# A change to a kernel

A Trainium2 kernel in raw Bass. Each change is traced through the code before it is run; then its result is given, and at the end why.

## The inputs

From the reference program:

~~~python
D_MODEL = 1024
BATCH = 1
SEQ = 256
DEPTH = 2
DEC_BATCH = 8
DEC_SEQ = 4
PAST_LEN = 2048
PAGE_SIZE = 128
N_EVEN = (DEPTH + 1) // 2
N_ODD = DEPTH // 2
CONV_W = 4
EPS = 1e-6
D_RNN = D_MODEL
LRU_BLOCKS = 8
LRU_BW = D_RNN // LRU_BLOCKS
LRU_C = 8.0
D_INNER = 2 * D_MODEL
SSD_HEADDIM = 64
SSD_HEADS = D_INNER // SSD_HEADDIM
SSD_GROUPS = 4
SSD_HPG = SSD_HEADS // SSD_GROUPS
SSD_STATE = 128
SSD_CONV_DIM = D_INNER + 2 * SSD_GROUPS * SSD_STATE
SSD_IN_DIM = D_INNER + SSD_CONV_DIM + SSD_HEADS
SSD_CHUNK = 128
N_MEM = 256
MEM_HEADS = 4
MEM_HD = D_MODEL // MEM_HEADS
D_FF = 2816
N_EXPERTS = 8
TOP_K = 2
D_FF_EXPERT = 3584
kernel_name = 'hybrid_rglru_ssd_memxattn_decode_step'
~~~

The reference program's inputs, by name, type and shape:

~~~text
x_prompt: float32 [1, 256, 1024]
x_sample: float32 [8, 4, 1024]
state_lru_h: float32 [1, 8, 1024]
state_lru_conv: float32 [1, 8, 3, 1024]
state_ssd: float32 [1, 8, 32, 64, 128]
state_ssd_conv: float32 [1, 8, 3, 3072]
cache_mem_k: float32 [2, 8, 256, 4, 256]
cache_mem_v: float32 [2, 8, 256, 4, 256]
mem_prompt: float32 [1, 256, 1024]
norm_mix: float32 [2, 1024]
norm_mem: float32 [2, 1024]
norm_memkv: float32 [2, 1024]
norm_ffn: float32 [2, 1024]
norm_final: float32 [1024]
lru_w_in: float32 [1, 1024, 2048]
lru_conv_w: float32 [1, 4, 1024]
lru_conv_b: float32 [1, 1024]
lru_w_a: float32 [1, 8, 128, 128]
lru_b_a: float32 [1, 1024]
lru_w_x: float32 [1, 8, 128, 128]
lru_b_x: float32 [1, 1024]
lru_lam: float32 [1, 1024]
lru_w_out: float32 [1, 1024, 1024]
ssd_w_in: float32 [1, 1024, 5152]
ssd_conv_w: float32 [1, 4, 3072]
ssd_conv_b: float32 [1, 3072]
ssd_dt_bias: float32 [1, 32]
ssd_a_log: float32 [1, 32]
ssd_d: float32 [1, 32]
ssd_norm_g: float32 [1, 2048]
ssd_w_out: float32 [1, 2048, 1024]
mem_w_q: float32 [2, 1024, 1024]
mem_w_k: float32 [2, 1024, 1024]
mem_w_v: float32 [2, 1024, 1024]
mem_w_o: float32 [2, 1024, 1024]
ffn_w1: float32 [1, 1024, 2816]
ffn_w3: float32 [1, 1024, 2816]
ffn_w2: float32 [1, 2816, 1024]
moe_router: float32 [1, 1024, 8]
moe_w1: float32 [1, 8, 1024, 3584]
moe_w3: float32 [1, 8, 1024, 3584]
moe_w2: float32 [1, 8, 3584, 1024]
~~~

## The kernel

This version passes the check below. Parts that the changes do not touch are left out, as marked.

~~~python
from contextlib import ExitStack
import concourse.bass as bass
from concourse import mybir
F32 = mybir.dt.float32
F32R = mybir.dt.float32r
I32 = mybir.dt.int32
ALU = mybir.AluOpType
ACT = mybir.ActivationFunctionType
AX = mybir.AxisListType
P = 128
D = 1024
KD = D // P
# ... lines 13 to 17 left out
CW = 4
PADW = (SEQ + CW - 1) + NB * (TS + CW - 1)
PS0 = SEQ + CW - 1
DI = 2048
KI = DI // P
NXBC = 24
HEADS = 32
GROUPS = 4
MH = 4
NMEM = 256
FF = 2816
KF = FF // P
NE = 8
ROWS_BLOCKS = 3 * NE + 3
FIRST_BLOCK = (1, NE + 2)
FE = 3584
KFE = FE // P
FB = FE // 512
EPS = 1e-6
NEVER = -2.0 ** 60
CH = 1024
RAW = 7
HL = 7
CPE = 3 * KFE
assert CPE % RAW == 0 and CPE % HL == 0
SMALL = {}
_at = 0
for _name, _n in [("g_mix", 16), ("g_mem", 16), ("g_memkv", 16), ("g_ffn", 16),
                  ("lru_cw", 32), ("lru_cb", 8), ("b_a", 8), ("b_x", 8), ("lam", 8), ("h_prev", 64),
                  ("lru_prev", 192), ("ssd_cw", 96), ("ssd_cb", 24), ("ssd_g", 16), ("ssd_d", 16),
                  ("dt_b", 32), ("a_log", 32), ("router", 64), ("w_dt", 256),
                  ("ident", 128), ("tri", 128), ("tri_s", 32), ("last", 128), ("last_s", 32),
                  ("is_last", 8), ("in_seq", 8), ("ones", 128), ("before", 128),
                  ("lower", 64), ("ebase", 8), ("eps", 1)]:
# ... lines 52 to 58 stand in the diff
        for nb in range(2):
            q += [(("v", l, nb, 0), "act", 3), (("v", l, nb, 1), "act", 1)]
        return q
    def second(q, key):
# ... lines 63 to 73 stand in the diff
        q += [(("scores", l, h), "act", 0) for h in range(MH)]
        for b in range(NB):
            if b == NB // 2:
                q += [(("probs", l, i), "dve", 0) for i in range(4)]
            q += [(("s scores", l, b), "act" if b == NB - 1 else None, 2)]
        q += [(("o", l, j), "dve", 0) for j in range(KD)]
        q += [(("s probs", l), "act", 0)]
        q += [(("s o", l, b), "act" if b == NB - 1 else None, 2) for b in range(NB)]
        return q + [(("s o turn", l), "dve", 0)] + [(("mem out", l, j), "dve", 1) for j in range(KD)]
    p += attention(0)
    up = []
    for f in range(KF):
        up += [(("f1", f), "dve", 1), (("f3", f), "dve", 1)]
    p += second(up, ("norm", 2))
    p += [(("f2", j), "dve", -(-KF * (j + 1) // 8) + KF * j // -8) for j in range(KD)]
    p += [(("norm", 3), "act", 0)] + [(("xbc", c), "act", 1) for c in range(3)] + [("dt t", "act", 0), ("dt", "dve", 0)]
    p += [(("xbc", c), "act", 1) for c in range(3, NXBC)] + [(("z", c), "act", 1) for c in range(KI)]
    for t in range(3):
        p += [(("acs", t), "dve", 0), (("last", t), "dve", 0)]
        p += [(("xt", t, i), "dve", 0) for i in range(4)]
        p += [(("bt", t), "act", 0), (("cb", t), "dve", 0)]
        for hb in range(10):
            if hb < 8:
                p += [(("ab", t, hb), "act", 0)] + [(("state ab", hb), "act", 0)] * (t == 1)
            if hb >= 2:
                p += [(("y", t, hb - 2), "dve", 0)]
        if t < 2:
            p += [(("state", t, g), "act" if t == 0 else "dve", 0) for g in range(GROUPS)]
    p += [("s decay", "act", 0)]
    for b in range(NB):
        p += [(("y off", g, b), "dve" if b == NB - 1 else None, (g + 1) % 2) for g in range(GROUPS)]
        p += [(("s state", b, g), "dve", 0) for g in range(GROUPS)]
    p += [("y off turn", "dve", 0)]
    p += [(("gn", g), "act", 0) for g in range(GROUPS)]
# ... lines 108 to 114 left out
PLAN = plan()
KEY = {key: g for g, (key, _, _) in enumerate(PLAN)}
# ... lines 117 to 124 left out
    at, free = [], {}
# ... lines 126 to 144 left out
def build_program(nc, t):
# ... lines 146 to 148 left out
    FREED, BANK, BEFORE = [], [None] * len(PLAN), [None] * len(PLAN)
    freed_n = {"act": 0, "dve": 0}
    turn = [(b, None) for b in range(8)]
    for g, (key, eng, _) in enumerate(PLAN):
# ... lines 153 to 160 left out
        FREED.append((eng, freed_n[eng]) if eng else None)
    with ExitStack() as ctx:
# ... lines 163 to 166 left out
        def at(name, shape, dtype, offset):
            return nc.alloc_sbuf_tensor_at(name, [P] + shape, dtype, offset=offset, align_bytes=4)
# ... lines 169 to 173 left out
        area = -(-(o_small + NSMALL * 4) // 64) * 64
        SLOT = KD * NT * 4
        S = [area + i * SLOT for i in range(11)]
        tail = S[10] + SLOT
        end = nc.sbuf_usable_end
        raw = at("raw", [RAW, CH], F32, o_raw)
        w_hi = at("w_hi", [HL, CH], F32R, o_hi)
        w_lo = at("w_lo", [HL, CH], F32R, o_lo)
        rest = at("rest", [2 * HL, CH], F32, o_hi)
        x = at("x_res", [KD, NT], F32, o_x)
        small = at("small", [NSMALL], F32, o_small)
        def par(name):
            a, n = SMALL[name]
            return small[:, a:a + n]
        ident, tri, ones = par("ident"), par("tri"), par("ones")
        eps = par("eps")
        h = at("h", [KD, NT], F32, S[0])
        h_hi = at("h_hi", [KD, NT], F32R, S[1])
        h_lo = at("h_lo", [KD, NT], F32R, S[2])
        rt = at("rt", [NT], F32, tail)
        small_t = at("small_t", [NT], F32, tail)
        rs = at("rs", [NT], F32, tail + NT * 4)
        nc8 = at("nc8", [KD], F32, tail + 2 * NT * 4)
        sp = at("sp", [6, 96], F32, tail + 2 * NT * 4 + 64)
        dt_off = tail + 2 * NT * 4 + 64 + 6 * 96 * 4
        dt = at("dt", [3, HEADS], F32, dt_off)
        adt = at("adt", [3, HEADS], F32, dt_off + 384)
        acs = at("acs", [HEADS], F32, dt_off + 768)
        dec = at("dec", [HEADS], F32, dt_off + 896)
        cdec = at("cdec", [HEADS], F32, dt_off + 1024)
        last_dec = at("last_dec", [HEADS], F32, dt_off + 1152)
        assert dt_off + 1280 <= end, (dt_off + 1280, end)
        memx = at("memx", [KD, NMEM], F32, S[5])
# ... lines 207 to 213 stand in the diff
        assert dt_off + 2560 + (NMEM + 2) * 4 <= end
        gate = at("gate", [KD, NT], F32, S[3])
        conv = at("conv", [KD, PADW], F32, S[9])
        conv_t = at("conv_t", [2, PADW], F32, S[8])
        xc = at("xc", [KD, NT], F32, S[5])
        xc_hi = at("xc_hi", [KD, NT], F32R, S[6])
        xc_lo = at("xc_lo", [KD, NT], F32R, S[7])
        rg = at("rg", [KD, NT], F32, S[8])
        ig = at("ig", [KD, NT], F32, S[2])
        decay = at("decay", [KD, NT], F32, S[0])
        expm = at("expm", [KD, NT], F32, S[9])
        tanh = at("tanh", [KD, NT], F32, S[2])
        y_lru = at("y_lru", [KD, NT], F32, S[2])
        hs_t = at("hs_t", [KD, NB], F32, dt_off)
        lru_new_h = at("lru_new_h", [KD, 1 + NB], F32, dt_off + 256)
        lru_new_c = at("lru_new_c", [KD, 3 * (1 + NB)], F32, dt_off + 256 + 320)
        assert dt_off + 576 + 8 * 27 * 4 <= end
        q = at("q", [KD, NT], F32, S[3])
        kt = at("kt", [KD, NMEM], F32, S[4])
        vt = at("vt", [2, D], F32, S[5])
        pr = at("pr", [8, NMEM], F32, S[6])
        prs = at("prs", [NMEM], F32, S[3])
        prt = at("prt", [2, MH, SEQ], F32, S[7])
        qm = at("qm", [NB * 260], F32, S[8])
        pm = at("pm", [2, NB * 132], F32, S[1])
        att_hi = at("att_hi", [KD, NT], F32R, S[9])
        att_lo = at("att_lo", [KD, NT], F32R, S[10])
        so = at("so", [NMEM], F32, S[3] + 4096)
        mx = at("mx", [12], F32, dt_off + 1024)
        nmx = at("nmx", [12], F32, dt_off + 1024 + 64)
        rsum = at("rsum", [12], F32, dt_off + 1152)
        rinv = at("rinv", [12], F32, dt_off + 1216)
        f_hi = at("f_hi", [KF, NT], F32R, S[3])
# ... lines 247 to 321 left out
        ps = ctx.enter_context(nc.psum_tensor("ps", [P, 8, 512], F32))
# ... lines 323 to 328 left out
        kv_out = sem("kv_out")
# ... lines 330 to 333 left out
        lo_done = sem("lo_done")
        full = sem("full")
        act_freed = sem("act_freed")
        dve_freed = sem("dve_freed")
# ... lines 338 to 450 left out
        AHEAD = []
        for g in range(len(PLAN)):
# ... lines 453 to 470 left out
            AHEAD.append(min(ORDER[NEED[g]] + HL - 1, cap))
            assert AHEAD[g] >= ORDER[NEED[g]]
# ... lines 473 to 480 left out
        def bank(g, n=512, rows=P):
# ... lines 482 to 528 left out
        def _(act):
            ptr = [0]
            def hi_upto(n):
                while ptr[0] < min(n, NSPLIT):
                    o = ptr[0]
                    k = CHUNK_OF[o]
                    act.wait_ge(*landing(k))
                    if o >= HL:
                        act.wait_ge(full, max(CHUNK_GROUP[CHUNK_OF[o - HL]], AS_IS_BEFORE.get(o, 0)) + 1)
                    act.activation(w_hi[:, o % HL, :], landing_place(k), ACT.Copy).then_inc(hi_done, 1)
                    ptr[0] += 1
            def ready(key, n=512, rows=P):
                g = KEY[key]
                hi_upto(AHEAD[g])
# ... lines 543 to 551 left out
            def residual(key, gain):
                def wait_tile(j):
                    hi_upto(AHEAD[KEY[key + (j,)]])
                    act.wait_ge(dve_freed, FREED[KEY[key + (j,)]][1])
                squares_and_hi(wait_tile, x, h, h_hi, gain)
# ... lines 557 to 562 left out
            def values(l):
                for nb in range(2):
                    for m in range(2):
                        b = ready(("v", l, nb, m))
                        act.activation(vmem[l][:, m, nb * 512:(nb + 1) * 512], b, ACT.Identity,
                                       scale=rm[:, NMEM + m:NMEM + m + 1]).then_inc(act_freed, 1)
                act.wait_ge(act_freed, FREED[KEY["v", l, 1, 1]][1])
                act.dma_start(t["out_v"][l], vmem[l][:, :, :]).then_inc(kv_out, 16)
# ... lines 571 to 574 left out
            for j in range(KD):
                act.activation(mem_hi[0][:, j, :], memx[:, j, :], ACT.Identity,
                               scale=gains("g_memkv", 0)[:, j:j + 1]).then_inc(hh_done, 1)
                if j == 3:
                    hi_upto(1)
            for j in range(KD):
                act.activation(memsq[:, j, :], memx[:, j, :], ACT.Square).then_inc(sq_done, 1)
            root("mem norm", rmt, NMEM + 2)
            for j in range(KD):
                hi_upto(AHEAD[KEY["k", 0, j]])
                if j < 4:
                    for k in (2 * j, 2 * j + 1):
                        act.activation(mem_hi[1][:, k, :], memx[:, k, :], ACT.Identity,
                                       scale=gains("g_memkv", 1)[:, k:k + 1]).then_inc(hh_done, 1)
                else:
                    act.wait_ge(x_in, 16)
                    squares_and_hi(lambda j: None, x, h, h_hi, gains("g_mix", 0), 2 * j - 8, 2 * j - 6)
            act.wait_ge(dve_freed, FREED[KEY["k", 0, KD - 1]][1])
            act.dma_start(t["out_k"][0], kmem[0][:, :, :]).then_inc(kv_out, 16)
            act.wait_ge(rs_done, 1)
            values(0)
            act.wait_ge(sp_abs, 1)
            act.activation(sp[:, 1, 0:KD], sp[:, 0, 0:KD], ACT.Exp, scale=-1.0).then_inc(sp_exp, 1)
            act.wait_ge(sp_sum, 1)
            act.activation(sp[:, 3, 0:KD], sp[:, 2, 0:KD], ACT.Ln).then_inc(sp_ln, 1)
            root(("norm", 0), rt, NT)
            for j in range(KD):
                hi_upto(AHEAD[KEY["gate", j]])
                act.wait_ge(dve_freed, FREED[KEY["gate", j]][1])
                act.activation(gate[:, j, :], gate[:, j, :], ACT.Gelu_apprx_tanh).then_inc(gelu_done, 1)
            def first_tap(j):
                hi_upto(AHEAD[KEY["xb", j]])
                act.wait_ge(dve_freed, FREED[KEY["xb", j]][1])
                if j >= 2:
                    act.wait_ge(xc_done, j - 1)
                act.activation(conv_t[:, j % 2, 0:PADW - CW + 1], conv[:, j, 0:PADW - CW + 1], ACT.Identity,
                               scale=par("lru_cw")[:, 4 * j:4 * j + 1], bias=par("lru_cb")[:, j:j + 1]) \
                    .then_inc(tap_done, 1)
            first_tap(0)
# ... lines 614 to 622 stand in the diff
            for j in range(KD):
                b = ready(("i", j), NT)
# ... lines 625 to 632 stand in the diff
                            .then_inc(a_done, 1)
                        act.wait_ge(xi_done, k + 1)
                        act.activation(tanh[:, k, :], rg[:, k, :], ACT.Tanh, scale=nc8[:, k:k + 1]) \
                            .then_inc(e2_done, 1)
# ... lines 637 to 644 stand in the diff
                act.activation(xc_hi[:, j, :], y_lru[:, j, :], ACT.Copy).then_inc(yh_done, 1)
            values(1)
            act.wait_ge(kv_out, 64)
            residual(("lru out",), gains("g_mem", 0))
            def attention(l):
                root(("norm", 3 * l + 1), rt, NT)
                hi_upto(AHEAD[KEY["q", l, KD - 1]])
                act.wait_ge(dve_freed, FREED[KEY["q", l, KD - 1]][1])
                act.wait_ge(zero_done, 1 + 3 * l)
                act.activation(own(qm, KD), by_sequence(q[:, :, SEQ:NT]), ACT.Copy).then_inc(sh_done, 1)
                act.wait_ge(kv_in, 32 * (l + 1))
                for hd in range(MH):
                    b = ready(("scores", l, hd))
                    act.wait_ge(max_done, 5 * l + hd + 1)
                    for tt in range(2):
                        k = 2 * hd + tt
                        a = act.activation(pr[:, k, :], b[:, tt * NMEM:(tt + 1) * NMEM], ACT.Exp,
                                           bias=nmx[:, k:k + 1], scale=1.0 / 16, accum_out=rsum[:, k:k + 1])
                    a.then_inc(act_freed, 1)
                b = ready(("s scores", l, NB - 1), NMEM)
                act.wait_ge(max_done, 5 * l + 5)
                act.activation(prs[:, :], b, ACT.Exp, bias=nmx[:, 8:9], scale=1.0 / 16, accum_out=rsum[:, 8:9]) \
                    .then_inc(act_freed, 1)
                for j in range(KD):
                    b = ready(("o", l, j), SEQ)
                    act.activation(att_hi[:, j, 0:SEQ], b, ACT.Copy).then_inc(ah_done, 1)
                b = ready(("s probs", l), NMEM)
                act.wait_ge(zero_done, 2 + 3 * l)
                for m in range(2):
                    a = act.activation(own(pm[:, m, :], MH), by_sequence(
                        b[:, m * P:(m + 1) * P].rearrange("p (h s) -> p h s", h=MH)), ACT.Copy)
                a.then_inc(sh_done, 1)
                act.wait_ge(sh_done, 2 + 3 * l)
                act.nop().then_inc(act_freed, 1)
                b = ready(("s o", l, NB - 1), NMEM)
                act.activation(so[:, :], b, ACT.Copy).then_inc(act_freed, 1)
                b = ready(("s o turn", l), NMEM)
# ... lines 682 to 689 left out
            for f in range(KF):
                hi_upto(AHEAD[KEY["f1", f]])
                act.wait_ge(dve_freed, FREED[KEY["f1", f]][1])
# ... lines 693 to 696 left out
                hi_upto(AHEAD[KEY["f3", f]])
# ... lines 698 to 701 left out
            for j in range(KD):
                act.wait_ge(h_done, j + 1)
                act.activation(h_hi[:, j, :], h[:, j, :], ACT.Copy).then_inc(hh_done, 1)
            def step_sizes():
                few("dt", HEADS)
                hi_upto(AHEAD[KEY["dt"]])
# ... lines 708 to 716 left out
            for c in range(NXBC):
# ... lines 718 to 723 left out
                act.wait_ge(act_freed, FREED[KEY["xbc", c]][1])
# ... lines 725 to 772 left out
            for b_ in range(NB):
                tiles = slice(2 * b_, 2 * b_ + 2)
                hi_upto(AHEAD[KEY["s state", b_, 0]])
                act.wait_ge(yz_done, b_ + 1)
                act.activation(ysq[:, tiles, 0:SEQ], y[:, tiles, 0:SEQ], ACT.Square).then_inc(ysq_done, 1)
            hi_upto(AHEAD[KEY["gn", 0]])
# ... lines 779 to 867 left out
        def _(dve):
# ... lines 869 to 877 left out
            def ready(key, n=512, rows=P):
                g = KEY[key]
                lo_upto(AHEAD[g])
                dve.wait_ge(full, g + 1)
                return bank(g, n, rows)
            def act_read(key):
                lo_upto(AHEAD[KEY[key]])
                dve.wait_ge(act_freed, FREED[KEY[key]][1])
# ... lines 886 to 898 left out
            def residual(key, gain, count=None):
                for j in range(KD):
                    b = ready(key + (j,), NT)
                    dve.tensor_tensor(x[:, j, :], x[:, j, :], b, ALU.add).then_inc(dve_freed, 1)
                    if gain is not None and j:
                        scaled_lo(h_lo, x, gain, h_hi, j - 1, count + j)
# ... lines 905 to 908 left out
                if gain is not None:
                    scaled_lo(h_lo, x, gain, h_hi, KD - 1, count + KD)
# ... lines 911 to 942 left out
                    lo_upto(1)
            act_read("mem norm")
            link(dve.reciprocal(rm[:, :], rmt[:, :]))
            dve.engine_nop().then_inc(rs_done, 1)
            def key_tile(l, j):
                b = ready(("k", l, j), NMEM)
                dve.tensor_tensor(kmem[l][:, j, :], b, rm[:, 0:NMEM], ALU.mult).then_inc(dve_freed, 1)
            for j in range(KD):
                key_tile(0, j)
                for k in (2 * (j % 4), 2 * (j % 4) + 1):
                    if j < 4:
                        scaled_lo(mem_lo[1], memx, gains("g_memkv", 1), mem_hi[1], k, KD + k + 1)
                    else:
                        scaled_lo(h_lo, x, gains("g_mix", 0), h_hi, k, 2 * KD + k + 1)
            lo_upto(AHEAD[KEY["v", 0, 1, 1]])
            link(dve.tensor_scalar(nc8[:, :], par("lam"), -1.0, None, ALU.mult))
            softplus(nc8[:, :], KD, 1)
            dve.tensor_scalar(nc8[:, :], nc8[:, :], -8.0, None, ALU.mult).then_inc(c8_done, 1)
            act_read(("norm", 0))
            inverse(0)
            dve.wait_ge(kv_out, 32)
            for j in range(KD):
                b = ready(("gate", j), NT)
                dve.tensor_tensor(gate[:, j, :], b, rs[:, :], ALU.mult).then_inc(dve_freed, 1)
            dve.wait_ge(cinit, 1)
            def conv_lo(j):
                dve.wait_ge(xch_done, j + 1)
                lo_half(xc_lo[:, j, :], xc[:, j, :], xc_hi[:, j, :], xcl_done)
            def conv_input(j):
                b = ready(("xb", j), NT)
                dve.tensor_tensor(conv[:, j, CW - 1:PS0], b[:, 0:SEQ], rs[:, 0:SEQ], ALU.mult)
                dve.tensor_tensor(samples(conv[:, j, PS0:PADW], TS + CW - 1, CW - 1, TS),
                                  b[:, SEQ:NT].rearrange("p (b w) -> p b w", w=TS),
                                  rs[:, SEQ:NT].rearrange("p (b w) -> p b w", w=TS), ALU.mult) \
# ... lines 977 to 982 stand in the diff
                conv_tile(xc[:, j, :], conv[:, j, :], conv_t[:, j % 2, :], par("lru_cw")[:, 4 * j:4 * j + 4], xc_done)
# ... lines 984 to 998 stand in the diff
                        dve.wait_ge(e2_done, k + 1)
                        dve.scalar_tensor_tensor(expm[:, k, :], expm[:, k, :], 1.0, tanh[:, k, :],
                                                 ALU.add, ALU.mult).then_inc(q_done, 1)
                    else:
                        dve.wait_ge(root_done, k + 1)
                        link(dve.tensor_tensor(xc[:, k, :], xc[:, k, :], expm[:, k, :], ALU.mult))
                        dve.tensor_tensor_scan(xc[:, k, 0:SEQ], decay[:, k, 0:SEQ], xc[:, k, 0:SEQ], 0.0,
                                               ALU.mult, ALU.add)
            def tok(buf, k):
                return buf[:, :, SEQ:NT].rearrange("p j (b w) -> p j b w", w=TS)[:, :, :, k]
            before = par("h_prev").rearrange("p (j b) -> p j b", b=NB)
            for k in range(TS):
                link(dve.tensor_tensor(hs_t[:, :, :], tok(decay, k), before, ALU.mult))
                a = dve.tensor_tensor(tok(xc, k), hs_t[:, :, :], tok(xc, k), ALU.add)
                if k < TS - 1:
                    link(a)
                else:
                    a.then_inc(hs_done, 1)
                before = tok(xc, k)
            dve.wait_ge(hs_done, 1)
            dve.wait_ge(gelu_done, KD)
            for j in range(KD + 1):
                if j < KD:
                    dve.tensor_tensor(y_lru[:, j, :], xc[:, j, :], gate[:, j, :], ALU.mult).then_inc(y_done, 1)
                if j:
                    dve.wait_ge(yh_done, j)
                    lo_half(xc_lo[:, j - 1, :], y_lru[:, j - 1, :], xc_hi[:, j - 1, :], yl_done)
            residual(("lru out",), gains("g_mem", 0), 3 * KD)
            def attention(l):
                act_read(("norm", 3 * l + 1))
                inverse(3 * l + 1)
                for j in range(KD):
                    b = ready(("q", l, j), NT)
                    dve.tensor_tensor(q[:, j, :], b, rs[:, :], ALU.mult).then_inc(dve_freed, 1)
# ... lines 1033 to 1040 left out
                dve.tensor_tensor(pr[:, 0:8, :], pr[:, 0:8, :],
                                  rinv[:, 0:8].unsqueeze(2).broadcast_to([P, 8, NMEM]), ALU.mult) \
                    .then_inc(pn_done, 1)
                for i in range(4):
                    b = ready(("probs", l, i))
                    dve.tensor_copy(prt[:, i // 2, 2 * (i % 2):2 * (i % 2) + 2, :], b).then_inc(dve_freed, 1)
                b = ready(("s scores", l, NB - 1), NMEM)
# ... lines 1048 to 1052 left out
                for j in range(KD):
                    b = ready(("o", l, j), SEQ)
                    dve.wait_ge(ah_done, (KD + 1) * l + j + 1)
                    lo_half(att_lo[:, j, 0:SEQ], b, att_hi[:, j, 0:SEQ], dve_freed)
                b = ready(("s o turn", l), NMEM)
                dve.wait_ge(ah_done, (KD + 1) * (l + 1))
                lo_half(att_lo[:, :, SEQ:NT].rearrange("p (h d) s -> p h d s", d=2),
                        b.rearrange("p (d h s) -> p h d s", d=2, h=MH),
                        att_hi[:, :, SEQ:NT].rearrange("p (h d) s -> p h d s", d=2), dve_freed)
# ... lines 1062 to 1068 left out
            for f in range(KF):
# ... lines 1070 to 1072 left out
                dve.tensor_tensor(f_s[:, f % 2, :], b, rs[:, :], ALU.mult).then_inc(dve_freed, 1)
# ... lines 1074 to 1077 left out
                dve.engine_nop().then_inc(dve_freed, 1)
# ... lines 1079 to 1084 left out
            for k in range(KD + 1):
# ... lines 1086 to 1088 left out
                if k:
                    dve.wait_ge(hh_done, 5 * KD + k)
                    lo_half(h_lo[:, k - 1, :], h[:, k - 1, :], h_hi[:, k - 1, :], hl_done)
            def step_sizes():
# ... lines 1093 to 1098 left out
                dve.engine_nop().then_inc(dve_freed, 1)
# ... lines 1100 to 1125 left out
            for tt, (c0, n) in enumerate(TOK):
# ... lines 1127 to 1132 left out
                dve.tensor_copy(acs[0:n, :], b).then_inc(dve_freed, 1)
# ... lines 1134 to 1136 left out
                dve.engine_nop().then_inc(dve_freed, 1)
                for i in range(4):
# ... lines 1139 to 1143 left out
                    dve.engine_nop().then_inc(dve_freed, 1)
# ... lines 1145 to 1149 left out
                dve.engine_nop().then_inc(dve_freed, 1)
# ... lines 1151 to 1166 left out
                def outputs(hb):
# ... lines 1168 to 1173 left out
                    a.then_inc(dve_freed, 1)
# ... lines 1175 to 1179 left out
                if tt == 1:
                    dve.wait_ge(sad_done, 1)
                    for g in range(GROUPS):
# ... lines 1183 to 1185 left out
                        dve.engine_nop().then_inc(dve_freed, 1)
# ... lines 1187 to 1193 left out
            for bq in range(NB):
# ... lines 1195 to 1201 left out
                if bq == NB - 1:
                    dve.wait_ge(dec_done, 5)
                    for g in range(GROUPS):
                        b = ready(("y off", g, NB - 1), 512, 32)
                        dst = yo[g // 2][0:32, (g % 2) * 512:(g % 2 + 1) * 512]
                        dve.tensor_tensor(dst.rearrange("p (h f) -> p h f", f=64),
                                          b.rearrange("p (h f) -> p h f", f=64),
                                          ea[0:32, 8 * g:8 * g + 8].unsqueeze(2).broadcast_to([32, 8, 64]), ALU.mult) \
                            .then_inc(dve_freed, 1)
                for g in range(GROUPS):
# ... lines 1212 to 1215 left out
                    dve.engine_nop().then_inc(dve_freed, 1)
            b = ready("y off turn")
            link(dve.tensor_tensor(y[:, :, SEQ:NT], y[:, :, SEQ:NT], b.rearrange("p (i s) -> p i s", i=KI), ALU.add))
            dve.engine_nop().then_inc(dve_freed, 1)
# ... lines 1220 to 1244 left out
            dve.engine_nop().then_inc(dve_freed, 1)
# ... lines 1246 to 1282 left out
            dve.engine_nop().then_inc(dve_freed, 1)
# ... lines 1284 to 1345 left out
        def _(pe):
            opened, used = [0], [0]
            def claim(key, n=512, rows=P):
                g = KEY[key]
                if BEFORE[g] is not None:
                    eng, v = FREED[BEFORE[g]]
                    pe.wait_ge(act_freed if eng == "act" else dve_freed, v)
# ... lines 1353 to 1383 left out
            def square(key, a_hi, a_lo, n=NT, halves=None, base=0):
                k = NEED[KEY[key]] - 1
                product(key, [(k, tl, tl) for tl in range(KD)], a_hi, a_lo, n, halves, base)
# ... lines 1387 to 1390 left out
            def few(key, w, cols):
# ... lines 1392 to 1397 left out
                pe.wait_ge(act_freed, FREED[KEY[key + " t"]][1])
                out = open_group(key, 3 * cols)
                for m, (c0, n) in enumerate(TOK):
                    a = pe.transpose(out[0:n, cols * m:cols * (m + 1)], small_t[0:cols, c0:c0 + n],
                                     ident[0:cols, 0:cols])
                close(a)
            def keys(l, js):
                for j in js:
                    square(("k", l, j), mem_hi[l], mem_lo[l], NMEM, hl_done if j == 0 else None, KD * l)
                    if l == 0 and j == 0:
                        out = open_group("mem norm", NMEM + 2)
                        pe.wait_ge(acc_done, KD - 1)
                        pe.matmul(out[:, 0:NMEM], ones, rt[:, 0:NMEM], start=True, stop=True)
                        for m in range(2):
                            a = pe.matmul(out[:, NMEM + m:NMEM + m + 1], rt[:, m * P:(m + 1) * P], ones[:, 0:1],
                                          start=True, stop=True)
                        close(a)
            def values(l):
                for nb in range(2):
                    outs = [open_group(("v", l, nb, m)) for m in range(2)]
                    for c in range(4):
                        hi, lo = weights(NEED[KEY["v", l, nb, 1]] - 4 + c)
                        for kk in range(2):
                            w = slice(kk * 512, (kk + 1) * 512)
                            ka = 2 * c + kk
                            for m in range(2):
                                a = mm3(outs[m], mem_hi[l][:, ka, m * P:(m + 1) * P],
                                        mem_lo[l][:, ka, m * P:(m + 1) * P], hi[:, w], lo[:, w], ka == 0, ka == KD - 1)
                                if ka == KD - 1:
                                    close(a)
            pe.wait_ge(small_in, 16)
            keys(0, range(KD))
            values(0)
            for j in range(KD):
# ... lines 1432 to 1446 stand in the diff
            def attention(l):
                for j in range(KD):
                    square(("q", l, j), h_hi, h_lo, NT, hl_done if j == 0 else None, (3 + 3 * l) * KD)
                    if j == 0:
                        norm(("norm", 3 * l + 1), 3 * l + 1)
                pe.wait_ge(dve_freed, FREED[KEY["q", l, KD - 1]][1])
                pe.wait_ge(kv_in, 32 * (l + 1))
                for hd in range(MH):
                    out = open_group(("scores", l, hd))
                    for tt in range(2):
                        for dd in range(2):
                            j = 2 * hd + dd
                            a = pe.matmul(out[:, tt * NMEM:(tt + 1) * NMEM], q[:, j, tt * P:(tt + 1) * P],
                                          kt[:, j, :], start=(dd == 0), stop=(dd == 1))
                    close(a)
                pe.wait_ge(sh_done, 1 + 3 * l)
                out_s = claim(("s scores", l, NB - 1), NMEM)
                for b in range(NB):
                    if b == NB // 2:
                        pe.wait_ge(pn_done, 2 * l + 1)
                        for i in range(4):
                            turned = open_group(("probs", l, i))
                            m = i // 2
                            for hh in range(2):
                                for tt in range(2):
                                    blk = 2 * (2 * (i % 2) + hh) + tt
                                    col = hh * SEQ + tt * P
                                    a = pe.transpose(turned[:, col:col + P], pr[:, blk, m * P:(m + 1) * P], ident)
                            close(a)
                    count(("s scores", l, b))
                    for dd in range(2):
                        keys_b = as_is(NEED[KEY["s scores", l, b]] - 2 + dd)
                        for hd in range(MH):
                            col = (b * KD + 2 * hd + dd) * 32
                            a = pe.matmul(out_s[32 * hd:32 * hd + 32, :], qm[:, col:col + 32],
                                          keys_b[:, hd * NMEM:(hd + 1) * NMEM],
                                          start=(b == 0 and dd == 0), stop=(b == NB - 1 and dd == 1))
                    close(a)
                for j in range(KD):
                    out = open_group(("o", l, j), SEQ)
                    if j == 0:
                        pe.wait_ge(dve_freed, FREED[KEY["probs", l, 3]][1])
# ... lines 1489 to 1492 left out
                out = open_group(("s probs", l), NMEM)
# ... lines 1494 to 1497 left out
                out_o = claim(("s o", l, NB - 1), NMEM)
                pe.wait_ge(sh_done, 2 + 3 * l)
                for b in range(NB):
                    count(("s o", l, b))
                    for m in range(2):
                        values_b = as_is(NEED[KEY["s o", l, b]] - 2 + m)
                        for hd in range(MH):
                            col = (b * MH + hd) * 32
                            a = pe.matmul(out_o[32 * hd:32 * hd + 32, :], pm[:, m, col:col + 32],
                                          values_b[:, hd * NMEM:(hd + 1) * NMEM],
                                          start=(b == 0 and m == 0), stop=(b == NB - 1 and m == 1))
                    close(a)
                out = open_group(("s o turn", l), NMEM)
                pe.wait_ge(act_freed, FREED[KEY["s o", l, NB - 1]][1])
# ... lines 1512 to 1514 left out
                pe.wait_ge(dve_freed, FREED[KEY["s o turn", l]][1])
                for j in range(KD):
                    square(("mem out", l, j), att_hi, att_lo)
            attention(0)
            for f in range(KF):
                square(("f1", f), h_hi, h_lo, NT, hl_done if f == 0 else None, 4 * KD)
                if f == 0:
                    norm(("norm", 2), 2)
                square(("f3", f), h_hi, h_lo)
# ... lines 1524 to 1529 left out
            for c in range(NXBC):
                square(("xbc", c), h_hi, h_lo, NT, hl_done if c == 0 else None, 5 * KD)
                if c == 2:
                    few("dt", par("w_dt"), HEADS)
            for c in range(KI):
                square(("z", c), h_hi, h_lo)
            pe.wait_ge(adt_done, 1)
            pe.wait_ge(silu_done, NXBC)
            for tt, (c0, n) in enumerate(TOK):
# ... lines 1539 to 1542 left out
                pe.wait_ge(dve_freed, FREED[KEY["acs", tt]][1])
# ... lines 1544 to 1574 left out
                for hb in range(10):
# ... lines 1576 to 1582 left out
                    if hb == 0:
                        pe.wait_ge(dve_freed, FREED[KEY["xt", tt, 3]][1])
                    out = open_group(("y", tt, hb), 2 * n)
                    pe.wait_ge(mt_done, tt * 8 + hb + 1)
                    if tt == 1:
                        if hb == 0:
                            pe.wait_ge(act_freed, FREED[KEY["state", 0, GROUPS - 1]][1])
# ... lines 1590 to 1599 left out
                if tt < 2:
                    pe.wait_ge(act_freed, FREED[KEY["bt", tt]][1])
# ... lines 1602 to 1625 left out
            pe.wait_ge(dve_freed, FREED[KEY["y off", GROUPS - 1, NB - 1]][1])
# ... lines 1627 to 1666 left out
            pe.wait_ge(dve_freed, freed_n["dve"])
# ... lines 1668 to 1727 left out
        def _(pool):
# ... lines 1729 to 1742 left out
            pool.wait_ge(kv_out, 32)
# ... lines 1744 to 1748 left out
            pool.wait_ge(dve_freed, FREED[KEY["xb", KD - 1]][1])
# ... lines 1750 to 1766 left out
            def load_kv(l):
                pool.dma_start(kt[:, :, :], t["out_k"][l]).then_inc(kv_in, 16)
# ... lines 1769 to 1777 left out
            pool.wait_ge(kv_out, 64)
# ... lines 1779 to 1784 left out
            pool.wait_ge(dve_freed, FREED[KEY["f2", KD - 1]][1])
# ... lines 1786 to 1794 left out
            for c in range(NXBC):
                pool.wait_ge(act_freed, FREED[KEY["xbc", c]][1])
# ... lines 1797 to 1826 left out
            pool.wait_ge(act_freed, FREED[KEY["s decay"]][1])
# ... lines 1828 to 1858 left out
            pool.wait_ge(act_freed, FREED[KEY["ht", 5]][1])
# ... lines 1860 to 1902 left out
        at, n = SMALL[name]
# ... lines 1904 to 1931 left out
    j = np.arange(32)
    put("ident", np.eye(P))
    put("tri", i[:, None] <= i[None])
    put("tri_s", (j[:, None] <= j[None]) & (j[:, None] // TS == j[None] // TS))
    put("last", np.broadcast_to(i[:, None] == P - 1, (P, P)))
    put("last_s", j[:, None] == TS * (j[None] // TS) + TS - 1)
    put("is_last", j[:, None] == TS * np.arange(NB)[None] + TS - 1)
    put("in_seq", j[:, None] // TS == np.arange(NB)[None])
    put("ones", np.ones((P, P)))
    put("before", i[:, None] < i[None])
    e = np.arange(NE)
    put("ebase", np.broadcast_to(P * (e[None] + 1), (P, NE)))
    put("lower", np.broadcast_to((e[None] < e[:, None])[None], (P, NE, NE)))
    put("eps", np.full((P, 1), EPS))
    return s
def stream_inputs(np, a):
    def columns(w):
        w = np.asarray(w)
        k, n = w.shape
        return w.reshape(k // P, P, n // P, P).transpose(2, 1, 0, 3).reshape(n // P, P, k)
    def flat(w):
        w = columns(w)
        n, _, k = w.shape
        w = w.reshape(n, P, k // P, P).transpose(0, 2, 1, 3).reshape(-1, 8, P, P)
        return w.transpose(0, 2, 1, 3).reshape(-1, P, CH)
    def rows(w):
        w = np.asarray(w)
        k, n = w.shape
        w = w.reshape(k // (2 * P), 2, P, n // 512, 512)
        return w.transpose(3, 0, 2, 1, 4).reshape(-1, P, CH)
    def keys(c):
        c = np.asarray(c).reshape(NB, NMEM, MH, 2, P)
        return c.transpose(0, 3, 4, 2, 1).reshape(-1, P, CH)
    def values(c):
# ... lines 1966 to 1977 stand in the diff
    parts += attention(0)
    w1, w3 = columns(a["ffn_w1"][0]), columns(a["ffn_w3"][0])
    parts += [np.stack([w1, w3], 1).reshape(-1, P, CH), flat(a["ffn_w2"][0])]
    w_in = np.asarray(a["ssd_w_in"][0])
    parts += [columns(w_in[:, DI:DI + NXBC * P]), columns(w_in[:, :DI])]
    state = np.asarray(a["state_ssd"][0]).reshape(NB, 2, 16 * 64, P)
    parts += [state.transpose(0, 1, 3, 2).reshape(-1, P, CH)]
    parts += [flat(a["ssd_w_out"][0])]
    parts += attention(1)
    stream = np.concatenate(parts)
    assert stream.shape == (NSTAT, P, CH), stream.shape
    experts = np.empty((NE, CPE, P, CH), np.float32)
    for e in range(NE):
        up = experts[e, :8 * FB].reshape(FB, 2, 4, P, CH)
        up[:, 0] = rows(a["moe_w1"][0][e]).reshape(FB, 4, P, CH)
        up[:, 1] = rows(a["moe_w3"][0][e]).reshape(FB, 4, P, CH)
        experts[e, 8 * FB:] = np.asarray(a["moe_w2"][0][e]).reshape(KFE, P, CH)
    return stream, experts.reshape(NE * CPE, P, CH)
OUTS = {"out_x": (NT, D), "out_k": (2, P, KD, NMEM), "out_v": (2, P, 2, D),
        "out_lru_h": (P, KD, 1 + NB), "out_lru_c": (P, KD, 27), "out_ssd_c": (P, NXBC, 27),
        "out_ssd_p": (P, DI), "out_ssd_s": (NB, 2, P, CH)}
def kernel(**inputs):
    import numpy as np
    import concourse.bacc as bacc
    from concourse.bass_utils import run_bass_kernel_spmd
    a = {k: np.asarray(v) for k, v in inputs.items()}
    stream, experts = stream_inputs(np, a)
    def feature_major(v):
        return np.ascontiguousarray(v.reshape(v.shape[0], KD, P).transpose(2, 1, 0))
    arrays = {
        "stream": stream, "experts": experts, "small": small_inputs(np, a),
        "x": feature_major(np.concatenate([a["x_prompt"][0], a["x_sample"].reshape(NB * TS, D)])),
        "mem": feature_major(a["mem_prompt"][0]),
        "g_fin": np.ascontiguousarray(np.broadcast_to(a["norm_final"][None], (P, D))),
# ... lines 2012 to 2024 left out
    mem_k = np.stack([tokens(r["out_k"][l]) for l in range(2)]).reshape(2, 1, NMEM, MH, 256)
    mem_v = np.asarray(r["out_v"]).transpose(0, 2, 1, 3).reshape(2, 1, NMEM, MH, 256)
# ... lines 2027 to 2033 left out
~~~

## The check

Each version is built for the chip and then run in the instruction-level simulator with its race detector on. The run must end, and the outputs must be finite and agree with the reference within bounds. A version can fail by a data race, a semaphore race, a deadlock, NaN or inf, wrong values, a read of memory that it has not written, or a refusal by the build. The simulator fills memory that was never written with NaN and refuses most reads of bytes that still belong to an earlier tile.

## Change 1, to the kernel above

~~~diff
--- before.py
+++ after.py
@@ -52,7 +52,6 @@
     SMALL[_name] = (_at, _n)
     _at += _n
 NSMALL = _at
-EARLY = KD
 def plan():
     def memory(l):
         q = [(("k", l, j), "dve", 1) for j in range(KD)]
@@ -63,11 +62,12 @@
         return q[:1] + [(key, "act", 0)] + q[1:]
     p = second(memory(0), "mem norm")
     p += second([(("gate", j), "dve", 1) for j in range(KD)], ("norm", 0))
-    p += [(("xb", j), "dve", 1) for j in range(KD)]
-    p += memory(1)[:EARLY]
+    p += [(("xb", j), "dve", 1) for j in range(2)]
+    for j in range(KD):
+        p += memory(1)[j:j + 1] + [(("xb", j + 2), "dve", 1)] * (j + 2 < KD)
     p += [(("r", j), "act", int(j == 0)) for j in range(KD)]
     p += [(("i", j), "act", int(j == 0)) for j in range(KD)]
-    p += memory(1)[EARLY:]
+    p += memory(1)[KD:]
     p += [(("lru out", j), "dve", 1) for j in range(KD)]
     def attention(l):
         q = second([(("q", l, j), "dve", 1) for j in range(KD)], ("norm", 3 * l + 1))
@@ -207,7 +207,7 @@
         memsq = at("memsq", [KD, NMEM], F32, S[3])
         mem_hi = [at(f"mem_hi{l}", [KD, NMEM], F32R, (S[6], S[4])[l]) for l in range(2)]
         mem_lo = [at(f"mem_lo{l}", [KD, NMEM], F32R, (S[7], S[10] + 1024)[l]) for l in range(2)]
-        kmem = [at(f"kmem{l}", [KD, NMEM], F32, (S[9], S[1])[l]) for l in range(2)]
+        kmem = [at(f"kmem{l}", [KD, NMEM], F32, (S[9], S[0])[l]) for l in range(2)]
         vmem = [at(f"vmem{l}", [2, D], F32, S[8]) for l in range(2)]
         rmt = at("rmt", [NMEM + 2], F32, dt_off + 1472)
         rm = at("rm", [NMEM + 2], F32, dt_off + 2560)
@@ -614,9 +614,13 @@
             for j in range(KD):
                 if j + 1 < KD:
                     first_tap(j + 1)
+                if j:
+                    hi_upto(AHEAD[KEY["k", 1, j - 1]])
                 act.wait_ge(xc_done, j + 1)
                 act.activation(xc_hi[:, j, :], xc[:, j, :], ACT.Copy).then_inc(xch_done, 1)
-            hi_upto(AHEAD[KEY["k", 1, EARLY - 1]])
+            hi_upto(AHEAD[KEY["k", 1, KD - 1]])
+            act.wait_ge(dve_freed, FREED[KEY["k", 1, KD - 1]][1])
+            act.dma_start(t["out_k"][1], kmem[1][:, :, :]).then_inc(kv_out, 16)
             for j in range(KD):
                 b = ready(("r", j), NT)
                 act.activation(rg[:, j, :], b, ACT.Sigmoid, bias=par("b_a")[:, j:j + 1]).then_inc(act_freed, 1)
@@ -625,8 +629,8 @@
                 act.activation(ig[:, j, :], b, ACT.Sigmoid, bias=par("b_x")[:, j:j + 1]).then_inc(act_freed, 1)
             act.wait_ge(c8_done, 1)
             act.wait_ge(act_freed, FREED[KEY["r", KD - 1]][1])
-            for j in range(KD):
-                hi_upto(AHEAD[KEY["v", 1, 0, 0]])
+            act.wait_ge(kv_out, 48)
+            for j in range(KD):
                 for k in (2 * (j % 4), 2 * (j % 4) + 1):
                     if j < 4:
                         act.activation(decay[:, k, :], rg[:, k, :], ACT.Exp, scale=nc8[:, k:k + 1]) \
@@ -637,8 +641,6 @@
                     else:
                         act.wait_ge(q_done, k + 1)
                         act.activation(expm[:, k, :], expm[:, k, :], ACT.Sqrt, scale=-1.0).then_inc(root_done, 1)
-            act.wait_ge(dve_freed, FREED[KEY["k", 1, KD - 1]][1])
-            act.dma_start(t["out_k"][1], kmem[1][:, :, :]).then_inc(kv_out, 16)
             hi_upto(AHEAD[KEY["v", 1, 0, 0]])
             for j in range(KD):
                 act.wait_ge(y_done, j + 1)
@@ -977,6 +979,8 @@
                     .then_inc(dve_freed, 1)
             conv_input(0)
             for j in range(KD):
+                if j:
+                    key_tile(1, j - 1)
                 if j + 1 < KD:
                     conv_input(j + 1)
                 dve.wait_ge(tap_done, j + 1)
@@ -984,15 +988,12 @@
                 if j:
                     conv_lo(j - 1)
             conv_lo(KD - 1)
-            for j in range(EARLY):
-                key_tile(1, j)
+            key_tile(1, KD - 1)
             for j in range(KD):
                 act_read(("i", j))
                 dve.tensor_tensor(xc[:, j, :], xc[:, j, :], ig[:, j, :], ALU.mult).then_inc(xi_done, 1)
             dve.wait_ge(xi_done, KD)
             for j in range(KD):
-                if j >= EARLY:
-                    key_tile(1, j)
                 for k in (2 * (j % 4), 2 * (j % 4) + 1):
                     if j < 4:
                         dve.wait_ge(sqr_done, k + 1)
@@ -1432,15 +1433,17 @@
                 square(("gate", j), h_hi, h_lo, NT, hl_done if j == 0 else None, 2 * KD)
                 if j == 0:
                     norm(("norm", 0), 0)
-            for j in range(KD):
+            for j in range(2):
                 square(("xb", j), h_hi, h_lo)
-            keys(1, range(EARLY))
+            for j in range(KD):
+                keys(1, [j])
+                if j + 2 < KD:
+                    square(("xb", j + 2), h_hi, h_lo)
             for kind in ("r", "i"):
                 k = NEED[KEY[kind, 0]] - 1
                 for j in range(KD):
                     pe.wait_ge(xcl_done, j + 1)
                     product((kind, j), [(k, j, j)], xc_hi, xc_lo)
-            keys(1, range(EARLY, KD))
             values(1)
             for j in range(KD):
                 square(("lru out", j), xc_hi, xc_lo, NT, yl_done if j == 0 else None)
@@ -1966,12 +1969,14 @@
         return np.asarray(c).reshape(-1, P, CH)
     def memory(l):
         return [columns(a["mem_w_k"][l]), rows(a["mem_w_v"][l])]
-    parts = memory(0) + [columns(a["lru_w_in"][0])]
+    w_in = columns(a["lru_w_in"][0])
+    parts = memory(0) + [w_in[:KD + 2]]
     keys_1, values_1 = memory(1)
-    parts += [keys_1[:EARLY]]
+    for j in range(KD):
+        parts += [keys_1[j:j + 1], w_in[KD + 2 + j:KD + 3 + j]]
     for w in ("lru_w_a", "lru_w_x"):
         parts += [np.asarray(a[w][0]).transpose(1, 0, 2).reshape(1, P, CH)]
-    parts += [keys_1[EARLY:], values_1, columns(a["lru_w_out"][0])]
+    parts += [values_1, columns(a["lru_w_out"][0])]
     def attention(l):
         return [columns(a["mem_w_q"][l]), keys(a["cache_mem_k"][l]), values(a["cache_mem_v"][l]),
                 columns(a["mem_w_o"][l])]
~~~

### Trace

1. The hunks in order.
- `EARLY` is dropped. The plan becomes xb0, xb1, then k(1,j) followed by xb(j+2).
- `kmem[1]` moves from S[1] to S[0].
- ACT tap loop: adds `hi_upto(AHEAD[KEY["k", 1, j - 1]])`. After the loop the key DMA is issued, incrementing `kv_out`.
- ACT decay loop: adds `wait_ge(kv_out, 48)` and drops the `hi_upto` of v(1,0,0) inside. The old DMA site is removed.
- DVE: `key_tile(1, j - 1)` moves into the conv loop, and the last tile follows `conv_lo(KD - 1)`.
- PE: xb and k groups interleave.
- Host: the stream is interleaved the same way.

2. Does the PE order equal the plan? `full` counts groups by plan index. Plan: xb0, xb1, k0, xb2, k1, xb3, ..., k5, xb7, k6, k7. PE: `range(2)` gives xb0, xb1. Trip 0 gives k0, xb2; trip 3 gives k3, xb5; trip 5 gives k5, xb7; trips 6 and 7 give k6, k7. They are equal. Old `EARLY` was KD, so everything from r on is unchanged in the plan, and `keys(1, range(EARLY, KD))` was empty.

3. Does DVE free in plan order? `conv_input(0)` frees xb0. Trip 0 frees xb1. Trip 1 frees k0, xb2. Trip 4 frees k3, xb5. Trip 6 frees k5, xb7. Trip 7 frees k6 with no conv_input, and k7 comes after the loop. The `dve_freed` values therefore mean what `FREED` says.

4. Host stream. `columns(lru_w_in)` has 16 chunks: 8 gate, 8 xb. `w_in[:KD + 2]` is gate 0..7, xb0, xb1. Trip j adds keys_1[j] and w_in[10+j]. Trip 5 adds chunk 15, which is xb7; trips 6 and 7 add empty slices of shape (0, P, CH), which concatenate harmlessly. The r and i matrices come next, then values. The total stays constant for the `NSTAT` assertion. `w_in` is reassigned before its SSD use.

5. Why S[0], and what lives there? NT is 256 + 32 = 288, so SLOT is 8·288·4 = 9216 bytes; kmem[1] takes 8·256·4 = 8192. S[1] is `h_hi`, still read by xb2..xb7 while key tiles are written, so the old place would now clash. S[0] holds `h`, the squares for norm 0. Could a reader of those squares remain? The sum feeds the norm group, whose `root(("norm", 0), ...)` ACT evaluates, and DVE passes `act_read(("norm", 0))` before gate tiles. Key tile 0 comes later still. The accumulating lines are left out, but the norm result depends on every square, so their readers are done.

6. The next writer of S[0] is `decay`. ACT waits `dve_freed` for k7, issues the DMA out of kmem[1], handles r and i, then waits `kv_out` 48 before the first Exp. Can 48 be met early? The increments are out_k0, out_v0, out_k1 at 16 each; out_v1 is issued only in `values(1)`, afterwards. So 48 requires all three in full. The Trainium skill's DMA page warns that in-flight DMAs sharing a semaphore can fill one another's count; here the threshold is the total of all issued.

7. Can out_k1 satisfy a wait for 32? DVE passes `dve.wait_ge(kv_out, 32)` before the gate tiles, and out_k1 is issued after k7, so 32 was already reached with only the first two. The pool wait on 32 has the same value, made up by the same increments. The waits for 64 follow with out_v1.

8. The other operands of the key tiles. mem_hi[1] is S[4], mem_lo[1] begins at S[10]+1024 and ends at S[10]+9216. conv is 8·315·4 = 10080 bytes from S[9], ending at S[10]+864, so interleaved conv writes stop 160 bytes short. rm at dt_off+2560 is above lru_new_c, which ends at dt_off+1440. xc_hi and xc_lo overlie mem_hi[0] and mem_lo[0], last read by `values(0)`, before the gate groups.

9. Could ACT and DVE block each other in the loop? Trip j on ACT: `first_tap(j + 1)` needs xb(j+1) freed. DVE trip j frees k(j-1), xb(j+1) before its wait for `tap_done` j+1, and that tap came from ACT trip j-1. For j=1: tap 1 was issued in trip 0, DVE does k0, xb2, then conv_tile(1), then `conv_lo(0)` needing `xch_done` 1, given in ACT trip 0. For j=7: DVE does k6, conv_tile(7); ACT runs `hi_upto` for k6, then waits `xc_done` 8. DVE's conv_lo(7) gets `xch_done` 8, and k7 needs the `hi_upto` for k7 that ACT runs before its freed wait. No cycle.

10. Does a weight slot close a cycle? For a single-chunk group, the look-ahead of HL - 1 makes the last chunk wait on `full` of the preceding group. While ACT prepares xb(j+1), it waits on k(j-1), whose own high and low chunks were split when xb(j) was handled, well within the six ahead. The cap lines are left out, so their exact values are not established here.

11. What did the removed `hi_upto` in the decay loop supply? The identical call remains just after the loop. Meanwhile DVE waits `xi`, `sqr`, `e2` and `root`; its `act_read(("i", j))` wants only splits that ACT's `ready(("i", j))` made. `values(1)` can be later, but no instruction in the decay loops waits for it.

12. DVE reads after writes. conv_tile(7) follows key_tile(6), and conv_input(7) was a trip earlier; `tap_done` 8 comes from ACT after it waited for xb7's freed count, so the conv writes have landed. For xc, `conv_lo` waits on `xch_done`, issued after `xc_done`. Pool's wait for xb7 still covers all conv tiles, because xb7 remains the last xb in the freed order.

13. Banks. A key tile reads its bank after `full`, and PE reclaims through `BEFORE` and `FREED`, both computed from the new plan. ACT reads no PSUM between xb0 and k7. The r group needs `xcl_done`, given before k7's tile, and any bank k7 holds is freed independently of r.

14. Weighing: order, counts, slots and aliases all close. The riskiest new access is the decay write over kmem[1] while its DMA reads it; `act.wait_ge(kv_out, 48)` closes it. The residual doubt is in the unseen cap and pool lines. The forecast is a pass.

Verdict before the run: it passes the check (chance of passing: 86 in 100).

### Result

The version passed the check. It also gave the right result on a Trainium2 chip.

## Why change 1 passed

A near version failed with a data race:

~~~text
PsumBankConflict: PSUM bank conflict (core 0): PE WRITE(ps) and the earlier DVE READ(ps) both use PSUM bank 1, partitions 0-31, and nothing orders them: the earlier instruction is DVE instruction #113 and engine PE is only synchronized with DVE instructions through #111.
Prior Instruction I-5383 : DVE TensorTensor out=[dt.float32@conv_82_set+1207:[[2520, 128], [7, 8], [1, 4]]] in=[dt.float32@ps_set+768:[[4096, 128], [1, 32]], dt.float32@rs_60_set+256:[[288, 128], [1, 32]]] op=AluOpType.mult  update:S[dve_freed]++1
[cut]
~~~

From that version to this one (the hunks that bear on the fault; 7 others are left out):

~~~diff
--- before.py
+++ after.py
@@ -64,9 +63,10 @@
     p = second(memory(0), "mem norm")
     p += second([(("gate", j), "dve", 1) for j in range(KD)], ("norm", 0))
-    p += [(("xb", j), "dve", 1) for j in range(KD)]
-    p += memory(1)[:EARLY]
+    p += [(("xb", j), "dve", 1) for j in range(2)]
+    for j in range(KD):
+        p += memory(1)[j:j + 1] + [(("xb", j + 2), "dve", 1)] * (j + 2 < KD)
     p += [(("r", j), "act", int(j == 0)) for j in range(KD)]
     p += [(("i", j), "act", int(j == 0)) for j in range(KD)]
-    p += memory(1)[EARLY:]
+    p += memory(1)[KD:]
     p += [(("lru out", j), "dve", 1) for j in range(KD)]
     def attention(l):
@@ -978,4 +980,6 @@
             conv_input(0)
             for j in range(KD):
+                if j:
+                    key_tile(1, j - 1)
                 if j + 1 < KD:
                     conv_input(j + 1)
@@ -984,5 +988,4 @@
                 if j:
                     conv_lo(j - 1)
-                    key_tile(1, j - 1)
             conv_lo(KD - 1)
             key_tile(1, KD - 1)
@@ -1431,7 +1434,10 @@
                 if j == 0:
                     norm(("norm", 0), 0)
-            for j in range(KD):
+            for j in range(2):
                 square(("xb", j), h_hi, h_lo)
-            keys(1, range(EARLY))
+            for j in range(KD):
+                keys(1, [j])
+                if j + 2 < KD:
+                    square(("xb", j + 2), h_hi, h_lo)
             for kind in ("r", "i"):
                 k = NEED[KEY[kind, 0]] - 1
~~~

`dve_freed` is one counter. `pe.wait_ge(act_freed if eng == "act" else dve_freed, v)` takes the plan's ordinal as proof that a given tile has been read, so the DVE must free groups in plan order. Here both orders are xb0, xb1, k0, xb2, k1, ..., xb7, k6, k7. This comes from `memory(1)[j:j + 1]` in the plan and from `key_tile(1, j - 1)` placed before `conv_input(j + 1)`. The PE and the host stream follow the same order.

The near version kept all eight xb groups first in the plan, while its DVE ran `key_tile(1, j - 1)` at the end of each trip. Its freed order was xb0, xb1, xb2, k0, xb3. The plan's fourth xb value was therefore met by k0's increment.

The message fits. Output offset 1207 is 3·315 + 262, the sample part of `conv_input(3)`, and input offset 768 is 512 + 256, bank 1. Instruction #113 is that read, and #111 is likely `key_tile(1, 0)`, two instructions before it. PE then wrote bank 1 with the read unordered.

The rule about counts comes from the code. The Trainium skill's PSUM page says that a TensorE write and a VectorE read of one bank and quadrant at once is a collision.

The trace in hindsight. The forecast was right. Step 3 decided it: it walked the DVE increments against `FREED`, which is exactly what the near version breaks, and step 2 did the same for `full`. The byte counts recount: 9216, 8192, 10080, and the gap of 160. Step 5 leaned on left-out accumulating lines, step 10 on the left-out cap, and step 13 on the left-out lines that build `BEFORE` and `FREED`. The pass settles these doubts for the simulator, and the separate chip run gave the right result.

To carry over. When one cumulative semaphore frees PSUM banks by plan position, a change that moves a consumer must be checked by listing that engine's increments beside the plan's order, group by group.
